# A change to a kernel

A Trainium2 kernel in raw Bass. Each change is traced through the code before it is run; then its result is given, and at the end why.

## The inputs

From the reference program:

~~~python
D_MODEL = 1024
BATCH = 1
SEQ = 512
DEPTH = 2
DEC_BATCH = 8
DEC_SEQ = 8
PAST_LEN = 256
PAGE_SIZE = 128
D_MIX = D_MODEL
D_CONV = D_MIX // 4
N_HEADS = 8
HEAD_DIM = 64
N_KV = 2
GROUP = N_HEADS // N_KV
D_ATT = N_HEADS * HEAD_DIM
D_POOL = D_MIX - D_CONV - D_ATT
N_POOL = 4
POOL_GD = D_POOL // N_POOL
POOL_WINDOWS = (2, 4, 8, 16)
POOL_MAX = 16
CONV_W = 31
L_BLK = 64
TOP_N = 16
WINDOW = 512
Q_BLOCK = 128
DEC_Q_BLOCK = 1
FORCE = 1e4
NEG = -1e30
TINY = 1e-30
ATT_SCALE = HEAD_DIM ** -0.5
D_FF = 2816
N_EXPERTS = 8
TOP_K = 2
D_FF_E = 1408
ALPHA = (2 * DEPTH) ** 0.25
BETA = (8 * DEPTH) ** -0.25
LN_EPS = 1e-5
OFF_GLU = 2 * D_CONV
OFF_Q = OFF_GLU + D_ATT
OFF_KC = OFF_Q + 2 * N_KV * HEAD_DIM
OFF_KS = OFF_KC + 2 * N_KV * HEAD_DIM
OFF_KW = OFF_KS + 2 * N_KV * HEAD_DIM
OFF_GATE = OFF_KW + 3 * N_HEADS
D_IN = OFF_GATE + D_POOL
IN_SPLITS = (OFF_GLU, OFF_Q, OFF_KC, OFF_KS, OFF_KW, OFF_GATE)
kernel_name = 'hymba_conv_nsa_pool_deepnorm_step'
~~~

The reference program's inputs, by name, type and shape:

~~~text
x_prompt: float32 [1, 512, 1024]
x_sample: float32 [8, 8, 1024]
cache_cmp_kv: float32 [2, 20, 128, 2, 2, 64]
cache_slc_kv: float32 [2, 20, 128, 2, 2, 64]
cache_swa_kv: float32 [2, 8, 256, 2, 2, 64]
state_conv: float32 [2, 8, 30, 256]
state_pool: float32 [2, 8, 15, 256]
page_table: int32 [8, 2]
ln_in_g: float32 [1024]
ln_in_b: float32 [1024]
w_in: float32 [2, 1024, 2072]
b_in: float32 [2, 2072]
conv_dw_w: float32 [2, 31, 256]
conv_dw_b: float32 [2, 256]
conv_ln_g: float32 [2, 256]
conv_ln_b: float32 [2, 256]
conv_pw_w: float32 [2, 256, 256]
conv_pw_b: float32 [2, 256]
cmp_pe: float32 [2, 2, 64, 64]
cmp_w: float32 [2, 2, 4096, 64]
pool_w: float32 [2, 4, 64, 64]
pool_scale: float32 [2, 256]
w_out: float32 [2, 1024, 1024]
b_out: float32 [2, 1024]
ln1_g: float32 [2, 1024]
ln1_b: float32 [2, 1024]
ln2_g: float32 [2, 1024]
ln2_b: float32 [2, 1024]
ffn_w_gu: float32 [1, 1024, 5632]
ffn_w_dn: float32 [1, 2816, 1024]
moe_w_router: float32 [1, 1024, 8]
moe_b_router: float32 [1, 8]
moe_w_gu: float32 [1, 8, 1024, 2816]
moe_w_dn: float32 [1, 8, 1408, 1024]
~~~

## The kernel

This version passes the check below. Parts that the changes do not touch are left out, as marked.

~~~python
import concourse.bass as bass
import numpy as np
from concourse import mybir
from contextlib import ExitStack
F32 = mybir.dt.float32
F32R = mybir.dt.float32r
I32 = mybir.dt.int32
ALU = mybir.AluOpType
ACT = mybir.ActivationFunctionType
AX = mybir.AxisListType
P = 128
D = 1024
KD = D // P
SEQ, NB, TB = 512, 8, 8
NS = NB * TB
TOK = SEQ + NS
HALF = TOK // 2
DEPTH = 2
HD, NKV, GRP = 64, 2, 4
NH = NKV * GRP
PAST, PAGE = 256, 128
NPG = PAST // PAGE
LB = 64
NBP, NBS = SEQ // LB, PAST // LB
NBLK = NBP + NB * NBS
CW, PW = 31, 16
ALPHA = float((2 * DEPTH) ** 0.25)
EPS = 1e-5
FLOOR, TINY, BIG = -1e29, 1e-30, 3e32
DFF, DFE, NE = 2816, 1408, 8
NFC = DFF // 256
NEC = 6
# ... lines 33 to 36 left out
UP, US = CW - 1 + SEQ, CW - 1 + TB
# ... lines 38 to 44 stand in the diff
    for name, w in widths:
# ... lines 46 to 48 left out
PAR, NPAR = columns([("bin", 17), ("cw", 2 * CW), ("cb", 2), ("clg", 2), ("clb", 2), ("pwb", 2), ("psc", 2),
                     ("bo", KD), ("g1", KD), ("b1", KD), ("g2", KD), ("b2", KD)])
# ... lines 51 to 53 left out
def schedule():
# ... lines 55 to 63 stand in the diff
        out += [(f"lm1.{l}", "lnc"), (f"lv1.{l}", "act")]
# ... lines 65 to 76 left out
    def done(ins, event=own, start=0):
        ins.then_inc(event, 1)
        counts[id(event)] = counts[id(event)] + 1 if id(event) in counts else 1
        eng.wait_ge(event, start + counts[id(event)])
    return done
def program(nc, a):
    sched = schedule()
    ZI = {name: n for n, (name, _) in enumerate(sched)}
    ctx = ExitStack()
    with ctx:
        def sb(name, width, rows=P, dt=F32):
            return ctx.enter_context(nc.sbuf_tensor(name, [rows, width], dt))
        def in_place_of_next(name, width):
# ... lines 90 to 100 stand in the diff
        WR.append(sb("w1", 4096))
        WLO = in_place_of_next("w_low", 4096)
        WR.append(sb("w2", 4096))
        HLO = in_place_of_next("h_low", KD * TOK)
        QA = sb("qarena", 5 * D)
        KVZ = sb("kvz", 4 * TOK)
        GHI = in_place_of_next("hidden_high", 4096)
        CA = sb("carena", 4096)
# ... lines 109 to 111 left out
        PA = sb("parena", 5632)
        DLB = in_place_of_next("down_low", 4096)
        BIAS = sb("bias", NH * SEQ)
        PAR_ = sb("par", DEPTH * NPAR + 2 * KD)
        CON_ = sb("con", NCON)
        MEAN = sb("mean", P)
        MEANC = sb("meanc", P)
# ... lines 119 to 123 left out
        BQ = sb("bq", 4 * DEPTH)
        PT = sb("pages", NB * NPG, rows=1, dt=I32)
        SLOT = sb("slot", 10, dt=I32)
        TASK = sb("task", 2 * NT + 1, rows=1, dt=I32)
        PS = ctx.enter_context(nc.psum_tensor("ps", [P, 8, 512], F32))
# ... lines 129 to 138 left out
        wgate = X[:, 5 * TOK + 2 * EXT:5 * TOK + 2 * EXT + 192].rearrange("p (k n) -> p k n", k=KD)
# ... lines 140 to 142 left out
        qp = QA[:, 0:GRP * SEQ].rearrange("p (j n) -> p j n", j=GRP)
        qs = QA[:, NKV * GRP * SEQ:].rearrange("p (a b r) -> p a b r", a=NPAIR, b=2)
# ... lines 145 to 149 left out
        cmpt = PA[:, 0:2 * (NBLK + 1) * LB].rearrange("p (c b g l) -> p c b g l", c=2, g=NKV, l=LB // 2)
# ... lines 151 to 153 left out
        ptr = PA[:, 4096:5632].rearrange("p (s n) -> p s n", s=3)
# ... lines 155 to 160 stand in the diff
        piece_raw = [WR[1][:, D * i:D * (i + 1)] for i in range(4)]
        piece_parts = [(WHI[:, D * i:D * (i + 1)], WLO[:, D * i:D * (i + 1)]) for i in range(4)]
        silu = PA[:, 4 * TOK:5 * TOK]
        sq = PA[:, 5 * TOK:7 * TOK].rearrange("p (s n) -> p s n", s=2)
        hsum = PA[:, 8 * TOK:9 * TOK]
        std = PA[:, 7 * TOK:8 * TOK]
        poolw = CA[:, 2048:2048 + 2 * P].rearrange("p (c n) -> p c n", c=2)
        pww = CA[:, 2048 + 2 * P:2048 + 6 * P].rearrange("p (c n) -> p c n", c=2)
        cstd = CA[:, 2048 + 6 * P:2048 + 6 * P + TOK]
        csq = yt[:, 6:8, :]
        bias = BIAS[:, :].rearrange("p (h n) -> p h n", h=NH)
# ... lines 172 to 181 left out
        DOWN = [(0, 0), (1, 0), (2, 0), (0, 1), (1, 1), (3, 0)]
# ... lines 183 to 191 left out
        RT = KVZ[:, 640:1664]
# ... lines 193 to 201 left out
        def par(name, l, n=0, rows=P):
            at = l * NPAR + PAR[name] + n
            return PAR_[0:rows, at:at + 1]
        def z_pair(name):
            return 2 * (ZI[name] % 4)
        def pair(name, rows=P):
# ... lines 208 to 215 left out
        def pieces(name, rows=slice(0, P)):
            b = z_pair(name)
            return [(PS[rows, b, 0:HALF], 0, HALF), (PS[rows, b + 1, 0:SEQ - HALF], HALF, SEQ),
                    (PS[rows, b + 1, SEQ - HALF:HALF], SEQ, TOK)]
        def ev(name):
            return ctx.enter_context(nc.semaphore(name))
# ... lines 222 to 224 left out
        w_loaded = [ctx.enter_context(nc.semaphore(f"w_loaded{i}")) for i in range(3)]
# ... lines 226 to 231 stand in the diff
        z_full = ev("z_full")
        act_own, dve_own, pool_own = (ctx.enter_context(nc.semaphore(n)) for n in ("act_own", "dve_own", "pool_own"))
        consts_in = ctx.enter_context(nc.semaphore("consts_in"))
        x_in = [ctx.enter_context(nc.semaphore(f"x_in{i}")) for i in range(4)]
        states_in, pages_in, mixw_in = (ctx.enter_context(nc.semaphore(n)) for n in ("states_in", "pages_in", "mixw_in"))
        pair_in = [ctx.enter_context(nc.semaphore(f"pair_in{i}")) for i in range(2)]
        pt_in, out_kv, out_state, out_past = (ctx.enter_context(nc.semaphore(n)) for n in ("pt_in", "out_kv", "out_state", "out_past"))
        ones_set, qz_zeroed, zeros_set = ev("ones_set"), ev("qz_zeroed"), ev("zeros_set")
        ln_centered, ln_squared, ln_sq_used, ln_scaled, ln_out, ln_summed, h_high = (
            ev(n) for n in ("ln_centered", "ln_squared", "ln_sq_used", "ln_scaled", "ln_out", "ln_summed", "h_high_ready"))
# ... lines 242 to 245 left out
        h_scaled, gate_spread = ev("h_scaled"), ev("gate_spread")
# ... lines 247 to 249 left out
        x_turned, xT_ready, e_full, e_silu, e_hid, eT_full, eT_ready, e_down, e_yout = (
            ctx.enter_context(nc.semaphore(n)) for n in ("x_turned", "xT_ready", "e_full", "e_silu", "e_hid", "eT_full",
                                                         "eT_ready", "e_down", "e_yout"))
        ysb_free = ctx.enter_context(nc.semaphore("ysb_free"))
        x_high, up_high_ready, up_low_ready = (ctx.enter_context(nc.semaphore(n)) for n in ("x_high_ready", "up_high_ready", "up_low_ready"))
        dve_loop, act_loop = (ctx.enter_context(nc.semaphore(n)) for n in ("dve_loop", "act_loop"))
# ... lines 256 to 271 stand in the diff
                pieces_of["o", m, l] = len(piece_read)
# ... lines 273 to 283 left out
        ln_before = {}
        for i, (n, _) in enumerate(ln_order):
# ... lines 286 to 288 left out
        def ln_done(name):
            i, before = ln_before[name]
            return before + dict(ln_order)[name]
# ... lines 292 to 316 left out
        def _(sp):
            for i in range(4):
                sp.dma_start(x[:, 2 * i:2 * i + 2, :], a["xt"][:, 2 * i:2 * i + 2, :]).then_inc(x_in[i], 16)
# ... lines 320 to 334 stand in the diff
                if n >= 2:
                    sp.wait_ge(av_done, l * T_L + tiles_through(units.index(("sample", n - 2, None, 1))))
                elif n == 1:
                    sp.wait_ge(z_full, ZI[f"pw1.{l}"] + 1)
                for b in range(2):
                    for g in range(NPG):
                        sp.dma_start(cpair[:, n % 2, 0, b, g, :],
                                     a["slc_pages"][l, bass.ds(page[(2 * n + b) * NPG + g], 1), :, :].rearrange("a p n -> (a p) n")
                                     ).then_inc(pair_in[n % 2], 16)
                sp.dma_start(cpair[:, n % 2, 1], a["swa_pairs"][l, n]).then_inc(pair_in[n % 2], 16)
            def load_piece(l, p):
                if p >= 4:
# ... lines 347 to 358 stand in the diff
                                 a["state_pool"][l, :, c]).then_inc(states_in, 16)
# ... lines 360 to 362 left out
                for c in range(2):
                    sp.dma_start(ue[:, c, UP:].rearrange("p (b n) -> p b n", b=NB)[:, :, 0:CW - 1],
                                 a["state_conv"][l, :, c]).then_inc(states_in, 16)
                for b in range(NB):
                    for g in range(NPG):
                        at = NBP + b * NBS + g * (PAGE // LB)
                        sp.dma_start(cmpt[:, :, at:at + PAGE // LB],
# ... lines 370 to 389 stand in the diff
            sp.wait_ge(out_kv, 16 * 12)
            sp.wait_ge(av_done, T_L * DEPTH)
# ... lines 392 to 449 left out
        def _(pool):
# ... lines 451 to 453 left out
            done(nc.gpsimd.memset(ue[:, :, 0:CW - 1], 0.0))
# ... lines 455 to 461 stand in the diff
                    pool.wait_ge(z_free["dve"], freed(f"a{c}.{l}"))
                    pool.dma_start(a["out_conv_p"][l, c], ue[:, c, SEQ:UP]).then_inc(out_state, 16)
                    pool.dma_start(a["out_conv_s"][l, c],
                                   ue[:, c, UP:].rearrange("p (b n) -> p b n", b=NB)[:, :, TB:US]).then_inc(out_state, 16)
# ... lines 466 to 513 left out
        def _(act):
            done = in_order(act, act_own)
            def wait_z(name):
                act.wait_ge(z_full, ZI[name] + 1)
            def free_z(ins):
                done(ins, z_free["act"])
            def squares(lm, src, K, sq_):
                i, before = ln_before[lm]
                for k in range(K):
                    act.wait_ge(ln_centered, before + k + 1)
                    if k >= 2:
                        act.wait_ge(ln_sq_used, before - i + k - 1)
                    done(nc.scalar.activation(sq_[:, k % 2, :], src[:, k, :], ACT.Square), ln_squared)
            def deviation(lv, std_):
                wait_z(lv)
                free_z(nc.scalar.activation(flat(std_), pair(lv), ACT.Sqrt, bias=eps))
# ... lines 530 to 538 left out
            def shifted(lm, src, dst, b):
                for k in range(KD):
                    act.wait_ge(ln_scaled, ln_before[lm][1] + k + 1)
                    done(nc.scalar.activation(dst[:, k, :], src[:, k, :], ACT.Identity, bias=b(k)), ln_out)
# ... lines 543 to 559 stand in the diff
                        act.wait_ge(ln_out, ln_done("lm" if l == 0 else "lm2"))
                        if l == 1:
# ... lines 562 to 575 stand in the diff
                        for o in range(2):
                            done(nc.scalar.activation(cmpt[HD * o:HD * (o + 1), c, 0:NBP, g, :], rows[:, :, :, o], ACT.Copy), kc_spread)
                for c in range(2):
                    wait_z(f"p{c}.{l}")
                    for ps, lo, hi in pieces(f"p{c}.{l}"):
                        if hi <= SEQ:
                            done(nc.scalar.activation(ext[:, c, PW - 1 + lo:PW - 1 + hi], ps, ACT.Identity, bias=par("bin", l, 6 + c)))
                        else:
# ... lines 584 to 589 stand in the diff
                    src = gT[:, SEQ + 2 * TB * a_:SEQ + 2 * TB * (a_ + 1)].rearrange("p (b n) -> p b n", b=2)
                    ins = nc.scalar.activation(gx[:, a_ * P:(a_ + 1) * P].rearrange("p (b h n) -> p b h n", b=2, h=NH),
                                               src.unsqueeze(2).to_broadcast([24, 2, NH, TB]), ACT.Copy)
                    if a_ == NPAIR - 1:
# ... lines 594 to 605 stand in the diff
                    free_z(nc.scalar.activation(flat(yt[:, 6 + c, :]), pair(f"pm{c}.{l}"), ACT.Identity, scale=par("psc", l, c)))
# ... lines 607 to 661 left out
                for u in range(U_L + 3):
# ... lines 663 to 667 left out
                    for j in range(max(copies, heads)):
                        if j < copies:
# ... lines 670 to 677 stand in the diff
                act.wait_ge(o_out, O_L * (l + 1))
                for k in MIXED:
# ... lines 680 to 684 left out
                if l == 0:
# ... lines 686 to 693 left out
                    for c in range(NFC + 1):
                        for m in range(2 if c < NFC else 0):
# ... lines 696 to 699 left out
                            split_high(l, pieces_of[f"fg{m}", c] + 4)
# ... lines 701 to 707 stand in the diff
                r = P if t < 4 else NS
# ... lines 709 to 774 left out
        def _(dve):
            done = in_order(dve, dve_own)
            V = nc.vector
            def wait_z(name):
                dve.wait_ge(z_full, ZI[name] + 1)
# ... lines 780 to 790 left out
            def add_up(src, k):
                if k > 0:
                    first = src[:, 0, :] if k == 1 else hsum
                    ins = V.tensor_tensor(hsum, first, src[:, k, :], ALU.add)
                    if k == KD - 1:
# ... lines 796 to 803 stand in the diff
                    done(V.scalar_tensor_tensor(out=src[:, k, :], in0=src[:, k, :], scalar=g(k), in1=std,
                                                op0=ALU.mult, op1=ALU.mult), ln_scaled)
            def samples(ap):
                return ap.rearrange("p (b n) -> p b n", b=NB)
# ... lines 808 to 816 stand in the diff
                    dve.wait_ge(z_free["act"], freed(f"g{c}.{l}"))
                    wait_z(f"a{c}.{l}")
                    for ps, lo, hi in pieces(f"a{c}.{l}"):
                        if hi <= SEQ:
                            done(V.scalar_tensor_tensor(out=ue[:, c, CW - 1 + lo:CW - 1 + hi], in0=ps, scalar=par("bin", l, 2 + c),
                                                             in1=sig[:, c, lo:hi], op0=ALU.add, op1=ALU.mult))
                        else:
# ... lines 824 to 829 stand in the diff
                             (samples(conv[:, c, SEQ:TOK]), lambda k: samples(ue[:, c, UP:])[:, :, k:k + TB])]
                    for out_, src in views:
                        done(V.tensor_scalar(out_, src(0), par("cw", l, c * CW), par("cb", l, c), ALU.mult, ALU.add))
                    for k in range(1, CW):
                        for i, (out_, src) in enumerate(views):
# ... lines 835 to 840 stand in the diff
                dve.wait_ge(z_free["act"], freed(f"p1.{l}"))
# ... lines 842 to 856 left out
                first = pooled[:, :, 0:PW]
# ... lines 858 to 880 stand in the diff
                    ps = PS[0:HD, bk, 0:2 * (NBLK + 1)].rearrange("p (b g) -> p b g", g=NKV)
                    done(V.tensor_copy(SM[0:HD, 40:41], ps[:, NBLK, 0:1]))
                    if c == 0:
                        for g in range(NKV):
                            done(V.tensor_scalar(CBD[HD * g:HD * (g + 1), NBP * g:NBP * (g + 1)], ps[:, 0:NBP, g], SM[0:HD, 40:41], None, ALU.add))
# ... lines 886 to 896 stand in the diff
                gs = SM[:, 48:60].rearrange("p (a w) -> p a w", a=NPAIR)
# ... lines 898 to 992 left out
                def out(u):
# ... lines 994 to 1000 left out
                    else:
                        for g in range(NKV):
# ... lines 1003 to 1008 left out
                            else:
# ... lines 1010 to 1015 stand in the diff
# ... lines 1016 to 1020 left out
                    for j in range(GRP):
                        if j < to_max:
                            head_max(u, j)
                        if j < to_weigh:
# ... lines 1025 to 1030 stand in the diff
                dve.wait_ge(h_scaled, KD * (l + 1))
# ... lines 1032 to 1041 left out
                if l == 0:
# ... lines 1043 to 1047 left out
                    for c in range(NFC + 1):
# ... lines 1049 to 1060 left out
                        if c > 0:
                            for m in range(KD):
# ... lines 1063 to 1069 left out
                                if c == NFC:
# ... lines 1071 to 1077 stand in the diff
            each = lambda i: RT[:, 320 + 5 * i:325 + 5 * i]
# ... lines 1079 to 1213 left out
        def _(pe):
            M = nc.tensor.matmul
            def take(name):
                n = ZI[name]
                if n >= 4:
                    prev, owner = sched[n - 4]
                    pe.wait_ge(z_free[owner], freed(prev))
                return z_pair(name)
            def full(ins):
                ins.then_inc(z_full, 1)
            def halves():
                return [(0, slice(0, HALF)), (1, slice(HALF, TOK))]
            def product(name, steps, rows=P, normed=None):
                b = take(name)
                for i, (w, act_) in enumerate(steps):
                    if normed is not None:
                        pe.wait_ge(ln_out, normed + i + 1)
                    for n, cols in halves():
                        last = M(PS[0:rows, b + n, 0:HALF], w, act_[:, cols], start=(i == 0), stop=(i == len(steps) - 1))
                full(last)
            def means(lm, src, K, mean):
                product(lm, [(mean[:, :], src[:, k, :]) for k in range(K)])
            def variances(lm, lv, K, mean, sq_):
                before = ln_before[lm][1]
                b = take(lv)
                for k in range(K):
                    pe.wait_ge(ln_squared, before + k + 1)
                    for n, cols in halves():
                        last = M(PS[:, b + n, 0:HALF], mean[:, :], sq_[:, k % 2, cols], start=(k == 0), stop=(k == K - 1))
                    if k < K - 1:
                        last.then_inc(ln_sq_used, 1)
                full(last)
            def norm(lm, lv):
# ... lines 1247 to 1287 stand in the diff
                    b = take(f"vt{t}.{l}")
                    cols = slice(t * P, t * P + r)
# ... lines 1290 to 1295 stand in the diff
                for c in range(2):
                    product(f"pm{c}.{l}", [(poolw[:, c, :], pooled[:, c, :])])
                b = take(f"vct.{l}")
                pe.wait_ge(z_free["dve"], freed(f"cmp1.{l}"))
# ... lines 1300 to 1392 left out
                for u in range(U_L + 3):
# ... lines 1394 to 1412 left out
                    for e in range(scored, to_score):
# ... lines 1414 to 1428 stand in the diff
                    p = pieces_of["o", m, l]
# ... lines 1430 to 1561 left out
    bias = -slope[None, :, None] * dist[:, None, :]
    bias = np.where(dist[:, None, :] < 0, -1e30, bias)
# ... lines 1564 to 1600 left out
def layout(v):
    out = {}
    tok = np.concatenate([v["x_prompt"].reshape(SEQ, D), v["x_sample"].reshape(NS, D)])
    rows = lambda w: np.ascontiguousarray(w.reshape(-1, P, w.shape[-1]).transpose(1, 0, 2))
    out["xt"] = rows(np.ascontiguousarray(tok.T))
# ... lines 1606 to 1612 stand in the diff
    att = np.concatenate([256 + HD * hh + np.arange(HD) for j in range(GRP) for hh in (j, j + GRP)])
# ... lines 1614 to 1651 left out
    parts = []
# ... lines 1653 to 1678 left out
    rows = kv.reshape(DEPTH, 3, 2, NKV, HD, TOK).transpose(1, 0, 5, 2, 3, 4)
# ... lines 1680 to 1687 left out
~~~

## The check

Each version is built for the chip and then run in the instruction-level simulator with its race detector on. The run must end, and the outputs must be finite and agree with the reference within bounds. A version can fail by a data race, a semaphore race, a deadlock, NaN or inf, wrong values, a read of memory that it has not written, or a refusal by the build. The simulator fills memory that was never written with NaN and refuses most reads of bytes that still belong to an earlier tile.

## Change 1, to the kernel above

~~~diff
--- before.py
+++ after.py
@@ -38,7 +38,9 @@
 EP, ES = PW - 1 + SEQ, PW - 1 + TB
 EXT = EP + NB * ES
 NPAIR = NB // 2
+IN_ALL = 16
 SLOPE = [2.0 ** -(h + 1) for h in range(NH)]
+IN_TILES = ("g0", "g1", "a0", "a1", "ck", "cv", "sk", "sv", "wk", "wv", "p0", "p1", "q0", "q1", "q2", "q3")
 TILES = {"glu": ("g0", "g1", "a0", "a1"), "kcks": ("ck", "cv", "sk", "sv"), "kwp": ("wk", "wv", "p0", "p1"), "q": ("q0", "q1", "q2", "q3")}
 def columns(widths):
     at, out = 0, {}
@@ -55,9 +57,9 @@
     out = [("lm", "lnc"), ("lv", "act")]
     for l in range(DEPTH):
         out += [(f"{n}.{l}", "dve" if n[0] == "a" else "act") for key in ("glu", "kcks", "kwp") for n in TILES[key]]
-        out += [(f"gate.{l}", "act"), (f"cmp0.{l}", "dve"), (f"q0.{l}", "dve"), (f"q1.{l}", "dve"), (f"cm.{l}", "lnc")]
-        out += [(f"q2.{l}", "dve"), (f"q3.{l}", "dve"), (f"cvar.{l}", "act")]
-        out += [(f"vt{t}.{l}", "act") for t in range(5)]
+        out += [(f"gate.{l}", "act"), (f"cmp0.{l}", "dve"), (f"q0.{l}", "act"), (f"q1.{l}", "act"), (f"cm.{l}", "lnc")]
+        out += [(f"q2.{l}", "act"), (f"q3.{l}", "act")]
+        out += [(f"vt{t}.{l}", "act") for t in range(5)] + [(f"cvar.{l}", "act")]
         out += [(f"cmp1.{l}", "dve"), (f"pm0.{l}", "act"), (f"pm1.{l}", "act"), (f"vct.{l}", "act"), (f"gs.{l}", "dve")]
         out += [(f"pw{c}.{l}", "act") for c in range(2)]
         out += [(f"o{m}.{l}", "dve") for m in range(KD)]
@@ -90,11 +92,13 @@
             with nc.sbuf_tensor(name, [P, width], F32R) as t:
                 return t
         DHI = in_place_of_next("down_high", 4096)
+        INHI = in_place_of_next("in_high", KD * TOK)
         H = sb("h", KD * TOK)
         MHI = in_place_of_next("mixed_high", KD * TOK)
         X = sb("x", KD * TOK)
         HHI = in_place_of_next("h_high", KD * TOK)
         YT = sb("yt", KD * TOK)
+        INLO = in_place_of_next("in_low", KD * TOK)
         WHI = in_place_of_next("w_high", 4096)
         WR = [sb("w0", 4096)]
         WMID = in_place_of_next("w_middle", 4096)
@@ -155,6 +159,13 @@
         MIXED = (0, 1, 6, 7, 2, 3, 4, 5)
         tiles = lambda t: t[:, :].rearrange("p (k n) -> p k n", k=KD)
         h_parts = tiles(HHI), tiles(HLO)
+        in_parts = tiles(INHI), tiles(INLO)
+        in_at = [(WR[1], WMID, 512 + D * i) for i in range(3)] + [(WR[2], WLO, 3 * D)]
+        in_raw = [raw[:, at:at + D] for raw, _, at in in_at]
+        in_w_low = [low[:, at:at + D] for _, low, at in in_at]
+        in_w_high = [WLO[:, D * i:D * (i + 1)] for i in range(3)]
+        gate_parts = [WMID[:, 3584 + 192 * i:3584 + 192 * (i + 1)].rearrange("p (k n) -> p k n", k=KD) for i in range(2)]
+        cmpw = QA[:, 2048:4096].rearrange("p (l e) -> p l e", e=HD)
         mixed_parts = tiles(MHI), tiles(GLO)
         hid_parts = tuple(t[:, 0:4 * TOK].rearrange("p (s k n) -> p s k n", s=2, k=2) for t in (GHI, GLO))
         hid = PA[:, 5 * TOK:6 * TOK]
@@ -226,6 +237,10 @@
         d_loaded = [ctx.enter_context(nc.semaphore(f"d_loaded{i}")) for i in range(4)]
         dn_high_ready, dn_low_ready, eT_high_ready = (ctx.enter_context(nc.semaphore(n)) for n in ("dn_high_ready", "dn_low_ready", "eT_high_ready"))
         kc_spread = ev("kc_spread")
+        in_loaded = [ctx.enter_context(nc.semaphore(f"in_loaded{i}")) for i in range(4)]
+        cmp_in, bias_in = (ctx.enter_context(nc.semaphore(n)) for n in ("cmp_in", "bias_in"))
+        in_high, in_low, in_h_low, gate_high, gate_low, h_whole = (
+            ev(n) for n in ("in_high_ready", "in_low_ready", "in_h_low_ready", "gate_high_ready", "gate_low_ready", "h_whole_ready"))
         piece_in = [ctx.enter_context(nc.semaphore(f"piece_in{i}")) for i in range(4)]
         mixed_high, mixed_low = ev("mixed_high_ready"), ev("mixed_low_ready")
         w_high, w_low, h_low, hid_low = (ev(n) for n in ("w_high_ready", "w_low_ready", "h_low_ready", "hid_low_ready"))
@@ -256,16 +271,8 @@
         y_gathered = [ctx.enter_context(nc.semaphore(f"y_gathered{i}")) for i in range(4)]
         gate_exp, combined, dev_ready, first_picked = (ev(n) for n in ("gate_exp", "combined", "dev_ready", "first_picked"))
         fin_ready, out_y = ev("fin_ready"), [ctx.enter_context(nc.semaphore(f"out_y{i}")) for i in range(2)]
-        chunk_of = {}
-        for l in range(DEPTH):
-            for n in ["glu", "kcks", "kwp", "cmp", "q"]:
-                chunk_of[n, l] = len(chunk_of)
-        NWC = len(chunk_of)
-        last_read = {("glu", "a1"), ("kwp", "p1"), ("kcks", "sv"), ("q", "q3"), ("cmp", "cmp1")}
-        chunk_read = {}
-        for l in range(DEPTH):
-            for n, z in last_read:
-                chunk_read[chunk_of[n, l]] = z_full, ZI[f"{z}.{l}"] + 1
+        NWC = 0
+        in_read = [f"{n}.{l}" for l in range(DEPTH) for n in IN_TILES]
         pieces_of, piece_read, pieces_end = {}, [], []
         for l in range(DEPTH):
             for m in range(KD):
@@ -320,15 +327,16 @@
             sp.dma_start(PAR_[:, :], a["par"]).then_inc(consts_in, 16)
             sp.dma_start(CON_[:, :], a["con"]).then_inc(consts_in, 16)
             sp.dma_start(PT[:, :], a["page_table"]).then_inc(pt_in, 16)
-            sp.dma_start(BIAS[:, :], a["bias"]).then_inc(consts_in, 16)
-            def load_w(key, src, n=4096):
-                c = chunk_of[key]
-                if c >= 3:
-                    done, count = chunk_read[c - 3]
-                    sp.wait_ge(done, count)
-                if key == ("glu", 1):
+            def load_in(l, i):
+                n = l * IN_ALL + i
+                if i >= 4:
+                    sp.wait_ge(z_full, ZI[in_read[n - 4]] + 1)
+                elif l == 1 and i == 0:
                     sp.wait_ge(z_full, ZI[f"fd{KD - 1}.{NFC - 1}"] + 1)
-                sp.dma_start(WR[c % 3][:, 0:n], src).then_inc(w_loaded[c % 3], 16)
+                sp.dma_start(in_raw[n % 4], a["w_in"][l, i]).then_inc(in_loaded[n % 4], 16)
+            for i in range(4):
+                load_in(0, i)
+            sp.dma_start(BIAS[:, :], a["bias"]).then_inc(bias_in, 16)
             sp.wait_ge(pt_in, 16)
             page = [sp.value_load(PT[0:1, n:n + 1], min_val=0, max_val=a["cmp_pages"].shape[1] - 1) for n in range(NB * NPG)]
             def load_pair(l, n):
@@ -347,12 +355,12 @@
                     sp.wait_ge(w_low, p - 3)
                 if p == pieces_start[l]:
                     sp.wait_ge(z_full, ZI[f"cmp1.{l}"] + 1)
+                    sp.wait_ge(h_whole, KD * (l + 1))
                 sp.dma_start(piece_raw[p % 4], a["split_w"][p]).then_inc(piece_in[p % 4], 16)
             for l in range(DEPTH):
-                load_w(("glu", l), a["w_in"][l, 0])
-                load_w(("kcks", l), a["w_in"][l, 2])
-                load_w(("kwp", l), a["w_in"][l, 1])
-                sp.wait_ge(ln_out, ln_done("lm" if l == 0 else "lm2"))
+                for i in range(4 if l == 1 else 0):
+                    load_in(l, i)
+                sp.wait_ge(in_h_low, KD * (l + 1))
                 sp.dma_start(wgate, a["w_gate"][l]).then_inc(states_in, 16)
                 for c in range(2):
                     sp.dma_start(ext[:, c, EP:].rearrange("p (b n) -> p b n", b=NB)[:, :, 0:PW - 1],
@@ -370,20 +378,21 @@
                                      a["cmp_pages"][l, bass.ds(page[b * NPG + g], 1)].rearrange("a p c n -> (a p) c n")
                                      ).then_inc(pages_in, 16)
                 sp.dma_start(cmpt[:, :, NBLK], a["pe"][l]).then_inc(pages_in, 16)
-                load_w(("cmp", l), a["cmp_w"][l])
-                if l == 1:
-                    sp.wait_ge(z_full, ZI[f"fd{KD - 1}.{NFC - 1}"] + 1)
+                sp.dma_start(QA[:, 2048:4096], a["cmp_w"][l, :, 0:2048]).then_inc(cmp_in, 16)
                 sp.dma_start(poolw, a["pool_w"][l]).then_inc(mixw_in, 16)
                 sp.dma_start(pww, a["pw_w"][l]).then_inc(mixw_in, 16)
-                load_w(("q", l), a["w_in"][l, 3])
+                for i in range(4, IN_ALL):
+                    load_in(l, i)
+                sp.wait_ge(z_full, ZI[f"cmp0.{l}"] + 1)
+                sp.dma_start(QA[:, 2048:4096], a["cmp_w"][l, :, 2048:4096]).then_inc(cmp_in, 16)
                 sp.wait_ge(kc_spread, 8 * (l + 1))
                 sp.wait_ge(out_kv, 16 * 6 * (l + 1))
                 load_pair(l, 0)
                 sp.dma_start(a["out_past"][l], a["swa_cache"][l, :, TB:PAST, :]).then_inc(out_past, 16)
+                load_pair(l, 1)
+                load_pair(l, 2)
                 for p in range(pieces_start[l], pieces_start[l] + 4):
                     load_piece(l, p)
-                load_pair(l, 1)
-                load_pair(l, 2)
                 load_pair(l, 3)
                 for p in range(pieces_start[l] + 4, pieces_end[l]):
                     load_piece(l, p)
@@ -455,7 +464,7 @@
             done(nc.gpsimd.memset(SM[:, :], 0.0))
             done(nc.gpsimd.memset(CBD[:, :], 0.0))
             done(nc.gpsimd.memset(QA[:, NKV * GRP * SEQ:], 0.0), qz_zeroed)
-            pool.wait_ge(consts_in, 48)
+            pool.wait_ge(consts_in, 32)
             for l in range(DEPTH):
                 pool.wait_ge(states_in, 16 * 5 * (l + 1))
                 for c in range(2):
@@ -543,17 +552,36 @@
             def norm(lm, lv, src, dst, b):
                 deviations(lm, lv, src)
                 shifted(lm, src, dst, b)
+            def split_in_high(l, i):
+                n = l * IN_ALL + i
+                act.wait_ge(in_loaded[n % 4], 16 * (n // 4 + 1))
+                if i >= 3:
+                    wait_z(in_read[n - 3])
+                done(nc.scalar.activation(in_w_high[n % 3], in_raw[n % 4], ACT.Copy), in_high)
+            def norm_in(lm, lv, l, b):
+                squares(lm, x, KD, sq)
+                split_in_high(l, 0)
+                split_in_high(l, 1)
+                deviation(lv, std)
+                shifted(lm, x, in_parts[0], b)
+                split_in_high(l, 2)
             eps = SM[:, 42:43]
             act.wait_ge(qz_zeroed, 1)
             done(nc.scalar.activation(eps, SM[:, 41:42], ACT.Copy, bias=EPS))
             eps_last = SM[:, 43:44]
             done(nc.scalar.activation(eps_last, SM[:, 41:42], ACT.Copy, bias=EPS / ALPHA ** 2))
-            act.wait_ge(consts_in, 48)
-            norm("lm", "lv", x, h, lambda k: PAR_[:, DEPTH * NPAR + KD + k:DEPTH * NPAR + KD + k + 1])
+            act.wait_ge(consts_in, 32)
+            for l in range(DEPTH):
+                at = l * NPAR + PAR["bin"] + 12
+                done(nc.scalar.activation(BQ[:, 4 * l:4 * l + 4], PAR_[:, at:at + 4], ACT.Copy, scale=HD ** -0.5))
+            norm_in("lm", "lv", 0, lambda k: PAR_[:, DEPTH * NPAR + KD + k:DEPTH * NPAR + KD + k + 1])
             for l in range(DEPTH):
                 for c in range(2):
                     wait_z(f"g{c}.{l}")
                     free_z(nc.scalar.activation(flat(sig[:, c, :]), pair(f"g{c}.{l}"), ACT.Sigmoid, bias=par("bin", l, c)))
+                    split_in_high(l, 3 + c)
+                split_in_high(l, 5)
+                split_in_high(l, 6)
                 for c, name in enumerate(("ck", "cv")):
                     wait_z(f"{name}.{l}")
                     if c == 0:
@@ -562,14 +590,19 @@
                             act.wait_ge(out_kv, 16 * 6)
                     free_z(nc.scalar.activation(flat(kc_rows[:, c, :]), pair(f"{name}.{l}"), ACT.Identity, bias=par("bin", l, 8 + c)))
                     act.dma_start(a["out_kv"][l, c], kc_rows[:, c, :]).then_inc(out_kv, 16)
+                    split_in_high(l, 7 + c)
+                act.wait_ge(states_in, 16 * 5 * (l + 1))
+                done(nc.scalar.activation(gate_parts[0], wgate, ACT.Copy), gate_high)
                 for n, name in enumerate(("sk", "sv")):
                     wait_z(f"{name}.{l}")
                     free_z(nc.scalar.activation(flat(kvz[:, 2 + n, :]), pair(f"{name}.{l}"), ACT.Identity, bias=par("bin", l, 10 + n)))
                     act.dma_start(a["out_kv"][l, 2 + n], kvz[:, 2 + n, :]).then_inc(out_kv, 16)
+                    split_in_high(l, 9 + n)
                 for n, name in enumerate(("wk", "wv")):
                     wait_z(f"{name}.{l}")
                     free_z(nc.scalar.activation(flat(kvz[:, n, :]), pair(f"{name}.{l}"), ACT.Identity, bias=par("bin", l, 4 + n)))
                     act.dma_start(a["out_kv"][l, 4 + n], kvz[:, n, :]).then_inc(out_kv, 16)
+                    split_in_high(l, 11 + n)
                 for c in range(2):
                     for g in range(NKV):
                         rows = kc_rows[HD * g:HD * (g + 1), c, 0:SEQ].rearrange("p (b l o) -> p b l o", b=NBP, o=2)
@@ -584,6 +617,7 @@
                             free_z(nc.scalar.activation(
                                 ext[:, c, EP:].rearrange("p (b n) -> p b n", b=NB)[:, :, PW - 1:],
                                 ps.rearrange("p (b n) -> p b n", b=NB), ACT.Identity, bias=par("bin", l, 6 + c)))
+                    split_in_high(l, 13 + c)
                 wait_z(f"gate.{l}")
                 free_z(nc.scalar.activation(flat(gT), pair(f"gate.{l}", 24), ACT.Sigmoid, bias=par("bin", l, 16, 24)))
                 for a_ in range(NPAIR):
@@ -594,12 +628,34 @@
                         done(ins, gate_spread)
                     else:
                         done(ins)
+                def queries(j):
+                    name = f"q{j}.{l}"
+                    act.wait_ge(qz_zeroed, l + 1)
+                    wait_z(name)
+                    b = BQ[:, 4 * l + j:4 * l + j + 1]
+                    for ps, lo, hi in pieces(name):
+                        if hi <= SEQ:
+                            done(nc.scalar.activation(qp[:, j, lo:hi], ps, ACT.Identity, bias=b, scale=HD ** -0.5))
+                        else:
+                            for g in range(NKV):
+                                rows = slice(HD * g, HD * g + HD)
+                                for b2 in range(2):
+                                    at = b2 * HD + g * 32 + j * TB
+                                    ins = nc.scalar.activation(qs[rows, :, b2, at:at + TB],
+                                                               ps[rows, :].rearrange("p (a b n) -> p a b n", a=NPAIR, b=2)[:, :, b2, :],
+                                                               ACT.Identity, bias=b[rows, :], scale=HD ** -0.5)
+                                    (free_z if g == 1 and b2 == 1 else done)(ins)
+                queries(0)
+                split_in_high(l, 15)
+                queries(1)
+                queries(2)
                 squares(f"cm.{l}", conv, 2, csq)
-                deviation(f"cvar.{l}", cstd)
+                queries(3)
                 for t in range(5):
                     r = P if t < 4 else NS
                     wait_z(f"vt{t}.{l}")
                     free_z(nc.scalar.activation(vg[0:r, t, :], PS[0:r, z_pair(f"vt{t}.{l}"), 0:280], ACT.Copy))
+                deviation(f"cvar.{l}", cstd)
                 affine(f"cm.{l}", conv, conv, 2, "clg", "clb", l, ACT.Silu)
                 for c in range(2):
                     wait_z(f"pm{c}.{l}")
@@ -670,8 +726,8 @@
                             copy_tile(u - 3, j)
                         if j < heads:
                             exp(u - 1, j)
-                    if 4 <= u < 4 + KD:
-                        m = u - 4
+                    if 1 <= u < 1 + KD:
+                        m = u - 1
                         done(nc.scalar.activation(h[:, m, :], h[:, m, :], ACT.Identity, bias=par("bo", l, m), scale=ALPHA), h_scaled)
                     elif 16 <= u < 20:
                         split_high(l, pieces_start[l] + u - 16)
@@ -701,7 +757,7 @@
                             split_high(l, pieces_of[f"fu{m}", c] + 4)
                         for k in range(2 if c > 0 else 0):
                             split_high(l, pieces_of[k, c - 1] + 4)
-                    norm("lm2", "lv2", x, h, lambda k: par("b2", 0, k))
+                    norm_in("lm2", "lv2", 1, lambda k: par("b2", 0, k))
             wait_z("rl")
             free_z(nc.scalar.activation(flat(logits), pair("rl", NE), ACT.Copy))
             for t in range(5):
@@ -796,8 +852,14 @@
                         done(ins, ln_summed)
                     else:
                         done(ins)
-            def norm(lm, lv, src, g):
+            def split_in_low(l, i):
+                n = l * IN_ALL + i
+                dve.wait_ge(in_high, n + 1)
+                done(V.tensor_tensor(in_w_low[n % 4], in_raw[n % 4], in_w_high[n % 3].bitcast(F32), ALU.subtract), in_low)
+            def norm(lm, lv, src, g, l=None):
                 center(lm, src, KD)
+                for i in range(2 if l is not None else 0):
+                    split_in_low(l, i)
                 dve.wait_ge(z_free["act"], freed(lv))
                 done(V.reciprocal(std, std))
                 for k in range(KD):
@@ -808,9 +870,17 @@
             for k in range(KD):
                 dve.wait_ge(x_in[k // 2], 16)
                 add_up(x, k)
-            dve.wait_ge(consts_in, 48)
-            norm("lm", "lv", x, lambda k: PAR_[:, DEPTH * NPAR + k:DEPTH * NPAR + k + 1])
+            dve.wait_ge(consts_in, 32)
+            norm("lm", "lv", x, lambda k: PAR_[:, DEPTH * NPAR + k:DEPTH * NPAR + k + 1], 0)
             for l in range(DEPTH):
+                for k in range(KD):
+                    at = DEPTH * NPAR + KD + k
+                    b = PAR_[:, at:at + 1] if l == 0 else par("b2", 0, k)
+                    dve.wait_ge(ln_out, ln_before["lm" if l == 0 else "lm2"][1] + k + 1)
+                    done(V.scalar_tensor_tensor(out=in_parts[1][:, k, :], in0=x[:, k, :], scalar=b,
+                                                in1=in_parts[0][:, k, :].bitcast(F32), op0=ALU.add, op1=ALU.subtract), in_h_low)
+                for i in range(2, 5):
+                    split_in_low(l, i)
                 if l == 1:
                     dve.wait_ge(out_state, 16 * 8)
                 for c in range(2):
@@ -824,6 +894,8 @@
                             free_z(V.scalar_tensor_tensor(out=samples(ue[:, c, UP:])[:, :, CW - 1:], in0=samples(ps),
                                                           scalar=par("bin", l, 2 + c), in1=samples(sig[:, c, lo:hi]),
                                                           op0=ALU.add, op1=ALU.mult))
+                    if c == 0:
+                        split_in_low(l, 5)
                 dve.wait_ge(states_in, 16 * 5 * (l + 1))
                 for c in range(2):
                     views = [(conv[:, c, 0:SEQ], lambda k: ue[:, c, k:k + SEQ]),
@@ -835,6 +907,12 @@
                             ins = V.scalar_tensor_tensor(out=out_, in0=src(k), scalar=par("cw", l, c * CW + k), in1=out_,
                                                          op0=ALU.mult, op1=ALU.add)
                             (done(ins, conv_done) if k == CW - 1 and i == 1 else done(ins))
+                        taps = c * (CW - 1) + k - 1
+                        if taps % 5 == 1 and taps // 5 < IN_ALL - 6:
+                            split_in_low(l, 6 + taps // 5)
+                        if taps == 23:
+                            dve.wait_ge(gate_high, l + 1)
+                            done(V.tensor_tensor(gate_parts[1], wgate, gate_parts[0].bitcast(F32), ALU.subtract), gate_low)
                 dve.wait_ge(ln_out, ln_done("lm" if l == 0 else "lm2"))
                 done(V.memset(ext[:, :, 0:PW - 1], 0.0))
                 dve.wait_ge(states_in, 16 * 5 * (l + 1))
@@ -858,23 +936,6 @@
                 invt = CON_[:, CON["invt"]:CON["invt"] + 2 * PW].rearrange("p (c n) -> p c n", c=2)
                 done(V.tensor_tensor(first, win_b[:, :, PW - 1:2 * PW - 1], invt, ALU.mult))
                 done(V.tensor_tensor(first, first, ext[:, :, PW - 1:2 * PW - 1], ALU.subtract), pooled_ready)
-                def queries(j):
-                    name = f"q{j}.{l}"
-                    dve.wait_ge(qz_zeroed, l + 1)
-                    wait_z(name)
-                    b = par("bin", l, 12 + j)
-                    for ps, lo, hi in pieces(name):
-                        if hi <= SEQ:
-                            done(V.tensor_scalar(qp[:, j, lo:hi], ps, b, HD ** -0.5, ALU.add, ALU.mult))
-                        else:
-                            for g in range(NKV):
-                                rows = slice(HD * g, HD * g + HD)
-                                for b2 in range(2):
-                                    at = b2 * HD + g * 32 + j * TB
-                                    ins = V.tensor_scalar(qs[rows, :, b2, at:at + TB],
-                                                          ps[rows, :].rearrange("p (a b n) -> p a b n", a=NPAIR, b=2)[:, :, b2, :],
-                                                          b[rows, :], HD ** -0.5, ALU.add, ALU.mult)
-                                    (free_z if g == 1 and b2 == 1 else done)(ins)
                 def blocks(c):
                     wait_z(f"cmp{c}.{l}")
                     bk = z_pair(f"cmp{c}.{l}")
@@ -886,11 +947,7 @@
                     done(V.tensor_scalar(cct[0:HD, c, :], ps[:, 0:NBLK, 0], SM[0:HD, 40:41], None, ALU.add))
                     free_z(V.tensor_scalar(cct[HD:P, c, :], ps[:, 0:NBLK, 1], SM[0:HD, 40:41], None, ALU.add))
                 blocks(0)
-                queries(0)
-                queries(1)
                 center(f"cm.{l}", conv, 2)
-                queries(2)
-                queries(3)
                 scale(f"cvar.{l}", conv, 2, cstd)
                 blocks(1)
                 wait_z(f"gs.{l}")
@@ -1010,6 +1067,7 @@
                                 done(ins)
                     group[0] += 1
                 dve.wait_ge(out_state, 16 * 8 * (l + 1))
+                dve.wait_ge(bias_in, 16)
                 for u in range(U_L + 4):
                     to_max = to_weigh = 0
                     if u < U_L:
@@ -1025,6 +1083,11 @@
                             weigh(u - 2, j)
                     if u >= 4 and u % 2 == 1:
                         out(u - 4)
+                    if 2 <= u < 2 + KD:
+                        m = u - 2
+                        dve.wait_ge(h_scaled, KD * l + m + 1)
+                        done(V.scalar_tensor_tensor(out=h[:, m, :], in0=in_parts[1][:, m, :].bitcast(F32), scalar=ALPHA, in1=h[:, m, :],
+                                                    op0=ALU.mult, op1=ALU.add), h_whole)
                     if 16 < u <= 20:
                         split_low(l, pieces_start[l] + u - 17)
                 assert entry[0] == (l + 1) * S_L
@@ -1071,7 +1134,7 @@
                                     add_up(x, m)
                             for k in range(2):
                                 split_low(l, pieces_of[k, c - 1] + 4)
-                    norm("lm2", "lv2", x, lambda k: par("g2", 0, k))
+                    norm("lm2", "lv2", x, lambda k: par("g2", 0, k), 1)
             dve.wait_ge(moe_in, 32)
             mc = lambda name: MC[:, MCON[name]:MCON[name] + NE]
             cols = lambda i: RT[:, 40 * i:40 * i + 40].rearrange("p (t e) -> p t e", e=NE)
@@ -1247,41 +1310,59 @@
                 pe.wait_ge(ln_summed, NORM[lm] + 1)
                 product(lm, [(MEAN[:, :], hsum)])
                 variances(lm, lv, KD, MEAN, sq)
-            def weights(key):
-                c = chunk_of[key]
-                pe.wait_ge(w_loaded[c % 3], 16 * (c // 3 + 1))
-                return WR[c % 3][:, :].rearrange("p (k n) -> p k n", k=KD)
+            def split_product(name, steps, split=None, rows=P):
+                b = take(name)
+                for i, ((w_hi, w_lo), (a_hi, a_lo)) in enumerate(steps):
+                    if split is not None:
+                        pe.wait_ge(split[0], split[1] + i + 1)
+                    for j, (w, act_) in enumerate(((w_hi, a_hi), (w_hi, a_lo), (w_lo, a_hi))):
+                        for n, cols in halves():
+                            last = M(PS[0:rows, b + n, 0:HALF], w, act_[:, cols], start=(i == j == 0), stop=(i == len(steps) - 1 and j == 2))
+                full(last)
             pe.wait_ge(ones_set, 1)
             norm("lm", "lv")
             for l in range(DEPTH):
-                def project(key, names, normed=None):
-                    w = weights((key, l))
+                def in_weights(i):
+                    n = l * IN_ALL + i
+                    pe.wait_ge(in_low, n + 1)
+                    return [w.rearrange("p (k n) -> p k n", k=KD) for w in (in_w_high[n % 3], in_w_low[n % 4])]
+                def project(*names):
                     for name in names:
-                        i = TILES[key].index(name)
-                        product(f"{name}.{l}", [(w[:, k, i * P:(i + 1) * P], h[:, k, :]) for k in range(KD)],
-                                normed=normed if i == 0 else None)
+                        w_hi, w_lo = in_weights(IN_TILES.index(name))
+                        split_product(f"{name}.{l}", [((w_hi[:, k, :], w_lo[:, k, :]), [part[:, k, :] for part in in_parts]) for k in range(KD)])
+                def project_first():
+                    first = [(f"{name}.{l}", take(f"{name}.{l}"), in_weights(i)) for i, name in enumerate(("g0", "g1"))]
+                    for k in range(KD):
+                        pe.wait_ge(ln_out, ln_before["lm" if l == 0 else "lm2"][1] + k + 1)
+                        for name, b, parts in first:
+                            for j, w in enumerate(parts):
+                                for n, cols in halves():
+                                    M(PS[:, b + n, 0:HALF], w[:, k, :], in_parts[0][:, k, cols], start=(k == j == 0), stop=False)
+                    for at, (name, b, parts) in enumerate(first):
+                        for k in range(KD):
+                            if at == 0:
+                                pe.wait_ge(in_h_low, KD * l + k + 1)
+                            for n, cols in halves():
+                                last = M(PS[:, b + n, 0:HALF], parts[0][:, k, :], in_parts[1][:, k, cols], start=False, stop=(k == KD - 1))
+                        full(last)
                 def compress(c):
-                    ch = chunk_of["cmp", l]
-                    pe.wait_ge(w_loaded[ch % 3], 16 * (ch // 3 + 1))
-                    w = WR[ch % 3][:, :].rearrange("p (c l e) -> p c l e", c=2, e=HD)
+                    pe.wait_ge(cmp_in, 16 * (2 * l + c + 1))
                     b = take(f"cmp{c}.{l}")
                     for i in range(LB // 2):
-                        last = M(PS[0:HD, b, 0:2 * (NBLK + 1)], w[:, c, i, :], cmpt[:, c, :, :, i].rearrange("p b g -> p (b g)"),
+                        last = M(PS[0:HD, b, 0:2 * (NBLK + 1)], cmpw[:, i, :], cmpt[:, c, :, :, i].rearrange("p b g -> p (b g)"),
                                  start=(i == 0), stop=(i == LB // 2 - 1))
                     full(last)
-                project("glu", TILES["glu"], normed=ln_before["lm" if l == 0 else "lm2"][1])
-                project("kcks", TILES["kcks"])
-                project("kwp", TILES["kwp"])
-                pe.wait_ge(states_in, 16 * 5 * (l + 1))
-                product(f"gate.{l}", [(wgate[:, k, :], h[:, k, :]) for k in range(KD)], rows=24)
+                project_first()
+                project("a0", "a1", *TILES["kcks"], *TILES["kwp"])
+                pe.wait_ge(gate_low, l + 1)
+                split_product(f"gate.{l}", [([part[:, k, :] for part in gate_parts], [part[:, k, :] for part in in_parts]) for k in range(KD)], rows=24)
                 pe.wait_ge(pages_in, 16 * (NB * NPG + 1) * (l + 1))
                 pe.wait_ge(kc_spread, 8 * (l + 1))
                 compress(0)
-                project("q", ("q0", "q1"))
+                project("q0", "q1")
                 pe.wait_ge(conv_done, 2 * (l + 1))
                 means(f"cm.{l}", conv, 2, MEANC)
-                project("q", ("q2", "q3"))
-                variances(f"cm.{l}", f"cvar.{l}", 2, MEANC, csq)
+                project("q2", "q3")
                 pe.wait_ge(z_free["act"], freed(f"gate.{l}"))
                 for t in range(5):
                     r = P if t < 4 else NS
@@ -1290,6 +1371,7 @@
                     nc.tensor.transpose(PS[0:r, b, 0:P], kvz[:, 3, cols], ident)
                     nc.tensor.transpose(PS[0:r, b, P:2 * P], kvz[:, 1, cols], ident)
                     full(nc.tensor.transpose(PS[0:r, b, 256:280], gT[:, cols], ident[0:24, 0:24]))
+                variances(f"cm.{l}", f"cvar.{l}", 2, MEANC, csq)
                 compress(1)
                 pe.wait_ge(mixw_in, 32 * (l + 1))
                 pe.wait_ge(pooled_ready, l + 1)
@@ -1414,15 +1496,6 @@
                         scores(u, e)
                 pe.wait_ge(s_read, S_L * (l + 1))
                 pe.wait_ge(o_out, O_L * (l + 1))
-                def split_product(name, steps, split=None):
-                    b = take(name)
-                    for i, ((w_hi, w_lo), (a_hi, a_lo)) in enumerate(steps):
-                        if split is not None:
-                            pe.wait_ge(split[0], split[1] + i + 1)
-                        for j, (w, act_) in enumerate(((w_hi, a_hi), (w_hi, a_lo), (w_lo, a_hi))):
-                            for n, cols in halves():
-                                last = M(PS[:, b + n, 0:HALF], w, act_[:, cols], start=(i == j == 0), stop=(i == len(steps) - 1 and j == 2))
-                    full(last)
                 def piece(p, at):
                     return tuple(w[:, at:at + P] for w in piece_parts[p % 4])
                 for m in range(KD):
@@ -1606,7 +1679,8 @@
     heads = [512 + HD * hh + np.arange(HD) for j in range(GRP) for hh in (j, j + GRP)]
     order = {"glu": np.r_[256:512, 0:256], "kwp": np.r_[1536:1792, 1816:2072], "kcks": np.r_[1024:1536], "q": np.concatenate(heads)}
     gate = np.r_[1792:1816]
-    out["w_in"] = np.stack([np.stack([rows(w[:, order[n]]).reshape(P, -1) for n in ("glu", "kwp", "kcks", "q")]) for w in v["w_in"]])
+    out["w_in"] = np.stack([np.stack([rows(w[:, order[n][P * i:P * (i + 1)]]).reshape(P, -1) for n in ("glu", "kcks", "kwp", "q") for i in range(4)])
+                            for w in v["w_in"]])
     out["w_gate"] = np.stack([rows(w[:, gate]) for w in v["w_in"]])
     cw = v["cmp_w"].reshape(DEPTH, 2, LB // 2, 2, HD, HD)
     out["cmp_w"] = np.ascontiguousarray(cw.transpose(0, 3, 4, 1, 2, 5)).reshape(DEPTH, P, 4096)
~~~

### Trace

1. Hunks in order.
- Constants: `IN_ALL = 16`, `IN_TILES`.
- `schedule`: q0 to q3 are freed by "act"; `cvar` moves behind `vt0..4`.
- Aliases `INHI` (over `H`) and `INLO` (declared just before `WHI`, which lies over `w0`), float32r, 4608 columns.
- Views `in_raw`, `in_w_low`, `in_w_high`, `gate_parts` in `w1`/`w2`; `cmpw` in `QA[:, 2048:4096]`.
- New semaphores; `chunk_of` removed, `NWC = 0`.
- SP: `load_in`, `bias_in`, two `cmp_w` loads, `h_whole` wait in `load_piece`, pair loads reordered.
- `consts_in` waits go from 48 to 32.
- ACT: `split_in_high`, `norm_in`, `BQ`, `gate_high`, `queries`, earlier `h` scaling.
- DVE: `split_in_low`, `in_h_low`, `gate_low`, `h_whole`; `queries` removed.
- PE: `split_product`, `project_first`, `compress`, moved `variances`.
- Host: `w_in` becomes 16 tiles per layer.

2. Layout. `w1` (with `WMID`): `in_raw[0..2]` at 512:1536, 1536:2560, 2560:3584; `gate_parts` at 3584:3776 and 3776:3968. `w2` (with `WLO`): `in_w_high` at 0:3072, `in_raw[3]` at 3072:4096. All disjoint. `in_w_low[n % 4]` overwrites its raw slot in place. `INLO` is 4608 wide over a 4096-wide `w0`, so it covers `w1[0:512]`, which ends where `in_raw[0]` begins. The aliases are released at once and hold no space.

3. `consts_in`: two DMAs remain (`PAR_`, `CON_`), total 32, and the three printed waits read 32. `BIAS` now signals `bias_in`, awaited by DVE ahead of the attention loop.

4. PSUM order for l = 0: lm 0, lv 1, g0 2, g1 3, a0 4, a1 5, ck 6, cv 7, sk 8, sv 9, wk 10, wv 11, p0 12, p1 13, gate 14, cmp0 15, q0 16, q1 17, cm 18, q2 19, q3 20, vt 21 to 25, cvar 26, cmp1 27. PE issues in this order. `project_first` opens g0 (banks 4, 5) and g1 (banks 6, 7), one `start` per bank, and calls `full` for g0 then g1.

5. Weight ring. `load_in` with `i >= 4` waits for `z_full` of tile n−4, the last reader of that slot. `split_in_high` with `i >= 3` waits for tile n−3, the last reader of `in_w_high[n % 3]`. For l = 1, n = 16, 17, 18 reuse the slots of 13, 14, 15 after layer 0's queries were drained by ACT itself. `split_in_low` waits `in_high >= n + 1`, and PE waits `in_low >= n + 1`. ACT issues 0,1,2 | 3,4 | 5,6 | 7,8 | 9,10 | 11,12 | 13,14 | 15. DVE issues 0,1 | 2,3,4 | 5 | 6 to 15 at taps 1, 6, ..., 46. Both give 16 increments per layer, in order.

6. Can the ring lock? `split_in_high(0, 4)` needs `load_in(0, 4)`, which needs g0 full (3); g0 needs `in_h_low` 8, which DVE gives before `split_in_low(2)`. ACT then does 5 (needs a0 full) and 6 (needs a1 full). a1 needs `in_low` 4 only. DVE's a0 step needs g0 freed, then `split_in_low(5)`; a1 needs g1 freed. PE's ck (index 4) needs g0 freed and `in_low` 5. `gate_low` at tap 23 needs `gate_high`, which follows `split_in_high(8)`, needing cv full and `in_low` 6. q3 needs `in_low` 16 at tap 46, needing `split_in_high(15)`, which waits for q0 full; q0 needs `in_low` 13 (tap 31). `conv_done` then releases cm. No cycle appears.

7. Later schedule. ACT: `queries(2)` needs q2 (19), which takes cmp0's pair, freed by DVE `blocks(0)`. `squares(cm)` needs DVE `center`, after `blocks(0)`. vt1 (22) needs cm freed by `center`. cvar (26) needs vt1 freed; ACT frees vt before `deviation`. ACT frees in schedule order: gate, q0 to q3, vt, cvar. `csq` has two slots for K = 2, so the late `variances` reads intact data. This closes.

8. `x` reuse. DVE now reads `x` in the `in_h_low` step, while `wgate` and `ext` lie in `X`. SP waits `in_h_low >= KD * (l + 1)` before those loads. ACT's `sig` write waits for g0 full, and PE passed `in_h_low` `KD * (l + 1)` in `project_first`. DVE's own later writes follow `done`. Ordered.

9. `INLO` against `load_piece`. DVE reads `in_parts[1]` up to u = 9. `piece_raw[0]` is `w1[0:1024]`, overlapping the tail; the first piece waits `h_whole >= 8(l + 1)`. `split_high` at u = 16 writes `WHI` (`w0`) after `piece_in`; the body of `split_high` is left out. Can the `h_whole` wait lock? It needs DVE at u = 9. `load_pair(l, 2)` now precedes it, and `load_pair(l, 3)` follows it. The unit order is left out, so whether sample 3 is needed before u = 9 cannot be formed; the diff moves pairs 1 and 2 ahead and leaves 3 behind.

10. `cmpw`. `QA` has 5120 columns; `qp` is 0:2048, `qs` starts at 4096, so `cmpw` touches neither. First load for l = 0: no earlier user; `cmp_in` 16 is awaited by `compress(0)`. The second load waits `z_full` of cmp0, so the reads are complete and only one DMA is in flight on `cmp_in`. For l = 1 the first load follows `in_h_low` 16, after all of layer 0's attention. Other views of `QA[:, 2048:4096]` sit in left-out lines. `poolw`/`pww` lost the `fd` wait, but `load_in(1, 0)` carries the same wait earlier on SP. The dropped `load_w(("cmp", l))` wait guarded only `WR`.

11. Layer 1 loads. `load_in(1, 0)` waits for the last `fd` product, the last PE reader of `WLO`; every raw piece was split before it. `load_in(1, 1..3)` follow on SP. `split_in_high(1, 0)` waits `in_loaded[0] >= 80` (n = 16: five loads). `in_parts` writes follow `lm2`.

12. `h` scaling. ACT rewrites `h[:, m, :]` from u = 1; the last PE reader of `INHI` is q3, which ACT awaited in `queries(3)`. DVE adds `ALPHA * low` after `h_scaled`, so h = ALPHA·(hi + lo) + bo. The reader after `dve.wait_ge(h_scaled, KD * (l + 1))` is on DVE by the printed wait. Names: the bytes are written as `INHI` and read as `H`; raw tensors alias by address, and ACT wrote all eight rows in `shifted`.

13. Values and operands. low = (x + b) − hi; `shifted` does not alter `x`. `BQ` = bias·0.125 with `scale=HD ** -0.5` equals (ps + b)·0.125; `BQ` has 8 columns, index 4l + j at most 7. Matmul pairs are float32r with float32r, 288 columns, 24 output partitions for the gate; `compress` pairs fp32 with fp32. DMAs target the F32 names, so none casts. The query writes keep input and output on the same partitions. Host order glu, kcks, kwp, q matches `IN_TILES`.

14. Weighing. No printed line yields a cycle, an unordered pair or a wrong count. The riskiest new access is the first piece load over `w1[0:512]` while DVE still reads `INLO`, closed by `sp.wait_ge(h_whole, KD * (l + 1))`. Remaining exposure lies in left-out lines: leftover `consts_in` or `w_loaded` counts, other `QA` views, unit order. The version is expected to pass.

Verdict before the run: it passes the check (chance of passing: 66 in 100).

### Result

The version read memory that it had not written, or went out of bounds.

~~~text
RuntimeError: Attempt to read data for sbuf tensor h (id: 8) accessed memory that's potentially conflicting with
  - in_high (line 92, 
~~~

## Trying a fix

Step 12 of the trace names the place and dismisses it: the bytes are "written as `INHI` and read as `H`". The message, cut inside the entry for `in_high`, refuses exactly that read, `h` over bytes that belong to `in_high`; address aliasing does not transfer them. The first printed reader is ACT's `h_scaled` line. Its source must carry the name `in_high`.

~~~diff
--- before.py
+++ after.py
@@ -729,5 +729,5 @@
                     if 1 <= u < 1 + KD:
                         m = u - 1
-                        done(nc.scalar.activation(h[:, m, :], h[:, m, :], ACT.Identity, bias=par("bo", l, m), scale=ALPHA), h_scaled)
+                        done(nc.scalar.activation(h[:, m, :], in_parts[0][:, m, :].bitcast(F32), ACT.Identity, bias=par("bo", l, m), scale=ALPHA), h_scaled)
                     elif 16 <= u < 20:
                         split_high(l, pieces_start[l] + u - 16)
~~~

The scaling now reads each row through the tensor that wrote it and writes the same bytes as `h`, so the `h_whole` step, which reads `h` after `h_scaled`, finds its own data. Counts and space are unchanged. `split_in_low` already reads `w1` and writes `w_middle` in place. What remains is a reader of `h` in left-out lines, or a later fault hidden so far, such as the piece loads behind `h_whole`; a pass is more likely than not. Chance of passing: 77 in 100.

The patched version passed the check.

The run confirms that the refused read was the source operand of the `h_scaled` line. The patch reads and writes the same bytes in the same order as the failing version, so it only quiets the check; the patched version was not run on a chip. It gives up no overlap and no part of the change. The run refused no other reader of `h`, in printed or left-out lines.

## Why change 1 failed

The deciding rule comes from the check: most reads through one tensor are refused while the bytes still belong to another, and this one was. Before the change `norm("lm", "lv", x, h, ...)` and its `lm2` twin wrote the normed input as `h`, so the in-place scaling read its own tensor's data.

In the changed version ACT itself wrote the rows earlier under `done`, so the read was ordered after its write and only the name was wrong.

The trace in hindsight. Step 12 reached the line and took address aliasing as enough, although the check refuses most reads of bytes that belong to an earlier tile. The diff showed the fault: both `norm(..., x, h, ...)` calls became `norm_in`, which leaves no printed write to `h` between `shifted` and the read at u = 1. The other printed new reads of `in_parts`, such as DVE's `in_parts[0][:, k, :].bitcast(F32)`, use the writer's name.

Step 14 ranked the `h_whole` overlap as riskiest and omitted the name mismatch. It also placed the remaining exposure in left-out lines, although the refused read is a printed line. The patched version passed with that wait unchanged, and no second fault showed.

To carry over. When a change redirects a write to an alias laid over a buffer, list every remaining read of the old name and check that a write of those bytes under that name comes between the alias's last write and the read; otherwise read through the alias. An in-place instruction on the old name is such a read.
